# Two-layer adaptive-norm trunk with attention, state-space mixer and squared-ReLU MLP

A Trainium2 kernel in Tile, and a series of changes to it. Each change is traced through the code, then its result is given.

The kernel runs two layers over up to 512 tokens held as eight 128-row feature tiles. Each fp32 operand of the large products is split into a high and a low part, and `mm3` sums three products per 128-row slice in one PSUM bank. Start-up computes the first norm and its modulation; in layer 0, `more_ada` pops further modulation tiles from `todo` between the matmuls, and `ada_bias` then finishes whole ranges of `modcs`. Each layer goes through attention and state-space heads, gated projections merged in `m1` and `mg`, a residual add, and a squared-ReLU MLP in four parts. Dependencies between engines follow from tile accesses, and reuse of a buffer is ordered by the slots of its tag.

## The inputs

The reference program's inputs, by name, type and shape:

~~~text
x: float32 [1, 256, 1024]
c: float32 [1, 1024]
ctx: float32 [1, 256, 1024]
c_ctx: float32 [1024]
ada_w: float32 [2, 1024, 6144]
ada_b: float32 [2, 6144]
norm_mix_g: float32 [2, 1024]
w_in: float32 [2, 1024, 11328]
conv_w: float32 [2, 5, 4096]
conv_b: float32 [2, 4096]
dt_bias_f: float32 [2, 32]
dt_bias_b: float32 [2, 32]
a_log_f: float32 [2, 32]
a_log_b: float32 [2, 32]
ssd_d: float32 [2, 32]
ssd_norm_g: float32 [2, 2048]
lambda_q1: float32 [2, 64]
lambda_k1: float32 [2, 64]
lambda_q2: float32 [2, 64]
lambda_k2: float32 [2, 64]
attn_subln_g: float32 [2, 128]
w_attn_o: float32 [2, 1024, 1024]
w_ssd_o: float32 [2, 2048, 1024]
w_out: float32 [2, 1024, 1024]
norm_mlp_g: float32 [2, 1024]
w_mlp1: float32 [2, 1024, 4096]
w_mlp2: float32 [2, 4096, 1024]
final_norm_g: float32 [1024]
~~~

## The kernel

This version passes the check below. Parts that the changes do not touch are left out, as marked.

~~~python
import math
from contextlib import ExitStack, nullcontext
import numpy as np
import concourse.bass as bass
import concourse.tile as tile
from concourse import mybir
from concourse._compat import with_exitstack
F32 = mybir.dt.float32
F32R = mybir.dt.float32r
BF16 = mybir.dt.bfloat16
I32 = mybir.dt.int32
AF = mybir.ActivationFunctionType
ALU = mybir.AluOpType
AX = mybir.AxisListType
PSUM = bass.MemoryType.PSUM
DRAM = bass.MemoryType.DRAM
P = 128
D = 1024
KD = D // P
SEQ = 256
TOK = 512
NT = 4
DEPTH = 2
G = 8
HPG = 4
HD = 64
KF = 4
NV = 8 + 8 + 16 + 160 + 32 + 16 + 1 + 48
VB = 288
EARLY = (0, 1, 2, 8, "c", "x", 3, "x", 5, 9, 6, -1, 10, -2, 11, -3, 7, 4, -4, 12, -5, 13, -6, 14, -7, 15, -8)
POOLF = ((6, 0), (6, 1), (7, 0), (7, 1))
HDVE = ((6, 1), (7, 0), (7, 1))
LATER = (((6, 0), (9, 1), (10, 0), (10, 1), (-5, 0), (-5, 1)), ((6, 1), (11, 0), (11, 1), (4, 0)), ((7, 0), (4, 1), (12, 0), (-6, 0), (12, 1)),
         ((7, 1), (13, 0), (-7, 0), (13, 1), (-6, 1)), ((14, 0), (14, 1)), ((15, 0), (15, 1), (-7, 1)), (), ())
@with_exitstack
def trunk(ctx, tc, x_in, c_in, c_col, ada_w, wt, wb, pv, rows, consts, fin_g, out):
    nc = tc.nc
    V, A, PE, GP = nc.vector, nc.scalar, nc.tensor, nc.gpsimd
    pool = lambda name, bufs=1, **kw: ctx.enter_context(tc.tile_pool(name=name, bufs=bufs, **kw))
    cp = pool("cp")
    wp = pool("wp")
    hp = pool("hp")
    sp = pool("sp")
    dp = pool("dp", space=DRAM)
    pp = pool("pp", bufs=3, space=PSUM)
    pm = pool("pm", bufs=5, space=PSUM)
    onecol = cp.tile([P, 1], F32, name="onecol")
    V.memset(onecol, 1.0)
    epsc = cp.tile([P, 1], F32, name="epsc")
    V.memset(epsc, 1e-6)
    cact_d = dp.tile([P, 2, D], F32, name="cact_d")
    modcs = []
    for l in range(DEPTH):
        modcs.append(cp.tile([P, 48, 2], F32, name=f"modc{l}"))
    def S_tile(i, n=TOK):
        return sp.tile([P, n], F32, tag=f"S{i}", name=f"S{i}")
    def raw_tile(src, n):
        raw = wp.tile([P, n], F32, tag="raw", name="raw", bufs=3)
        nc.sync.dma_start(raw, src)
        return raw
    def load_w(src, n=D, split=False):
        raw = raw_tile(src, n)
        hi = wp.tile([P, n], F32R, tag="whi", name="whi", bufs=3)
        A.copy(hi, raw)
        lo = wp.tile([P, n], F32R, tag="wlo", name="wlo", bufs=3)
        m = n // 2 if split else n
        GP.tensor_sub(lo[:, :m], raw[:, :m], hi[:, :m].bitcast(F32))
        if split:
            V.tensor_sub(lo[:, m:], raw[:, m:], hi[:, m:].bitcast(F32))
        return hi, lo
    def mm3(ps, w, xs, cols, first=True, last=True):
        hi, lo = w
        c = slice(*cols)
        nk = len(xs)
        for k, (xh, xl) in enumerate(xs):
            ks = slice(k * P, (k + 1) * P)
            PE.matmul(ps[:, c], lhsT=hi[:, ks], rhs=xh[:, c], start=first and k == 0, stop=False)
            PE.matmul(ps[:, c], lhsT=hi[:, ks], rhs=xl[:, c], start=False, stop=False)
            end = PE.matmul(ps[:, c], lhsT=lo[:, ks], rhs=xh[:, c], start=False, stop=last and k == nk - 1)
        return end
    def mm3_outer(pss, ws, xs, cols):
        c = slice(*cols)
        for k, (xh, xl) in enumerate(xs):
            ks = slice(k * P, (k + 1) * P)
            for ps, (hi, lo) in zip(pss, ws):
                PE.matmul(ps[:, c], lhsT=hi[:, ks], rhs=xh[:, c], start=k == 0, stop=False)
                PE.matmul(ps[:, c], lhsT=lo[:, ks], rhs=xh[:, c], start=False, stop=False)
            for ps, (hi, lo) in zip(pss, ws):
                PE.matmul(ps[:, c], lhsT=hi[:, ks], rhs=xl[:, c], start=False, stop=k == KD - 1)
    def rsqrt_small(pl, y, x, shp):
        t = pl.tile(shp, F32, tag="nwt", name="nwt", bufs=2)
        V.tensor_scalar(t.bitcast(I32), x.bitcast(I32), 1, None, op0=ALU.logical_shift_right)
        V.tensor_scalar(y.bitcast(I32), t.bitcast(I32), -1.0, float(0x5F3759DF), op0=ALU.mult, op1=ALU.add)
        V.tensor_scalar(x, x, -0.5, None, op0=ALU.mult)
        for _ in range(3):
            V.tensor_mul(t, y, y)
            V.tensor_mul(t, t, x)
            V.scalar_tensor_tensor(out=y, in0=t, scalar=1.5, in1=y, op0=ALU.add, op1=ALU.mult)
    last_y = [None]
    def traced(engine):
        return next(i for i in reversed(nc.cur_bb.bb.instructions) if i.engine == engine)
    def behind(ins):
        return tc.issue_after(ins.ins) if ins is not None else nullcontext()
    def rstd_cols(pl, parts, T, scale, eps, table=False, mid=None, pin=None):
        nt = T // P
        pss = []
        for t in range(nt):
            pss.append(pm.tile([P, 1], F32, tag="m", name="ps_ss"))
        with behind(pin):
            for i, a in enumerate(parts):
                for t in range(nt):
                    PE.matmul(pss[t], lhsT=a[:, t * P:(t + 1) * P], rhs=onecol, start=i == 0, stop=i == len(parts) - 1)
        if mid:
            mid()
        m = pl.tile([P, nt], F32, tag="nm", name="nm", bufs=2)
        y = pl.tile([P, nt], F32, tag="ny", name="ny", bufs=2)
        if table:
            r = pl.tile([P, nt], F32, tag="nr", name="nr", bufs=2)
            for t in range(nt):
                A.activation(r[:, t:t + 1], pss[t], AF.Sqrt, scale=scale, bias=epsc)
                V.tensor_scalar(m[:, t:t + 1], pss[t], -0.5 * scale, -0.5 * eps, op0=ALU.mult, op1=ALU.add)
            V.reciprocal(y, r)
            V.tensor_mul(r, y, y)
            V.tensor_mul(r, r, m)
            last_y[0] = V.scalar_tensor_tensor(out=y, in0=r, scalar=1.5, in1=y, op0=ALU.add, op1=ALU.mult)
        else:
            for t in range(nt):
                V.tensor_scalar(m[:, t:t + 1], pss[t], scale, eps, op0=ALU.mult, op1=ALU.add)
            rsqrt_small(pl, y, m, [P, nt])
        return y
    def rstd_rows(y, T, pin=None):
        pb = pm.tile([P, T], F32, tag="m", name="ps_bc")
        with behind(pin):
            for t in range(T // P):
                PE.matmul(pb[:, t * P:(t + 1) * P], lhsT=y[:, t:t + 1].to_broadcast([P, P]), rhs=ident,
                          start=True, stop=True)
        return pb
    def rstd_bc(pl, parts, T, scale, eps, table=False, mid=None):
        return rstd_rows(rstd_cols(pl, parts, T, scale, eps, table, mid), T)
    def sumsq(accs, src, T, f):
        if f == 0:
            A.activation(accs, src, AF.Square)
            return [accs]
        sq = t1.tile([P, T], F32, tag="ht", name="sq", bufs=3)
        A.activation(sq, src, AF.Square)
        if f == KD - 1:
            return [accs, sq]
        V.tensor_add(accs, accs, sq)
        return [accs]
    def ada(pl, ca, l, tiles, streams, split=(), load=None):
        for f in tiles:
            raw = (load or raw_tile)(ada_w[l, f], D)
            for s in streams:
                jt = "jka" if f in split else "jkv"
                junk = pl.tile([P, D], BF16, tag=jt, name=jt)
                if f in split:
                    pr = pl.tile([P, D], F32, tag="prod", name="prod", bufs=3)
                    GP.tensor_mul(pr, raw, ca[:, s, :])
                    A.activation(junk, pr, AF.Copy, scale=0.5, accum_out=modcs[l][:, f, s:s + 1])
                else:
                    V.tensor_tensor_reduce(out=junk, in0=raw, in1=ca[:, s, :], scale=0.5, scalar=0.0,
                                           op0=ALU.mult, op1=ALU.add, accum_out=modcs[l][:, f, s:s + 1])
    def ada_bias(l, f0, f1, ns):
        V.tensor_tensor(modcs[l][:, f0:f1, 0:ns], modcs[l][:, f0:f1, 0:ns],
                        pvs[l][:, 241 + f0:241 + f1].unsqueeze(2).to_broadcast([P, f1 - f0, ns]), op=ALU.add)
    def h_tiles():
        hs = []
        for k in range(KD):
            hi = hp.tile([P, TOK], F32R, tag=f"hh{k}", name=f"hh{k}")
            lo = hp.tile([P, TOK], F32R, tag=f"hl{k}", name=f"hl{k}")
            hs.append((hi, lo))
        return hs
    def norm_h(hs, xs, rb, sc, bi, s, k, dve=False):
        a, b = s * SEQ, s * SEQ + SEQ
        hi, lo = hs[k]
        t = t1.tile([P, SEQ], F32, tag="ht", name="ht", bufs=3)
        V.scalar_tensor_tensor(out=t, in0=xs[k][:, a:b], scalar=sc, in1=rb, op0=ALU.mult, op1=ALU.mult)
        if dve:
            A.activation(hi[:, a:b], t, AF.Identity, bias=bi)
            V.scalar_tensor_tensor(out=lo[:, a:b], in0=t, scalar=bi, in1=hi[:, a:b].bitcast(F32), op0=ALU.add, op1=ALU.subtract)
        else:
            A.activation(t, t, AF.Identity, bias=bi)
            A.copy(hi[:, a:b], t)
            GP.tensor_sub(lo[:, a:b], t, hi[:, a:b].bitcast(F32))
    def make_h(pl, hs, xs, rb, aff, bof, s, k, dve=False):
        norm_h(hs, xs, rb, aff[:, k, s:s + 1], bof[:, k, s:s + 1], s, k, dve)
    def affine(l, f0, g0, ns):
        a = npool.tile([P, KD, 2], F32, tag=f"aff{f0}{l}", name=f"aff{f0}{l}")
        V.scalar_tensor_tensor(out=a[:, :, 0:ns], in0=modcs[l][:, f0:f0 + 8, 0:ns], scalar=1.0,
                               in1=pvs[l][:, g0:g0 + 8].unsqueeze(2).to_broadcast([P, KD, ns]), op0=ALU.add, op1=ALU.mult)
        return a
    npool = ctx.enter_context(tc.tile_pool(name="np", bufs=1))
    cst = cp.tile([P, 8 * P + 544], F32, name="cst")
# ... lines 194 to 199 left out
    for l in range(DEPTH):
        pvs.append(cp.tile([P, NV], F32, name=f"pv{l}"))
    fing = cp.tile([P, KD], F32, name="fing")
    def load_consts():
        nc.sync.dma_start(cst[:, P:], consts[:, P:])
        nc.sync.dma_start(pvs[1], pv[1])
        nc.sync.dma_start(fing, fin_g)
    def v_mm(psv, toks, k, hi, lo, r, n):
        xh, xl = hs[k]
        for t in toks:
            ts_ = slice(t * P, (t + 1) * P)
            ps = psv[t]
            PE.matmul(ps[:, :n], lhsT=xh[:, ts_], rhs=hi[:, r], start=k == 0, stop=False)
            PE.matmul(ps[:, :n], lhsT=xl[:, ts_], rhs=hi[:, r], start=False, stop=False)
            end = PE.matmul(ps[:, :n], lhsT=xh[:, ts_], rhs=lo[:, r], start=False, stop=k == KD - 1)
        return end
    def v_ps(t):
        return pm.tile([P, TOK], F32, tag="m", name="ps_v")
    t1 = ctx.enter_context(tc.tile_pool(name="t1", bufs=1))
    first = len(nc.cur_bb.bb.instructions)
    with tc.tile_pool(name="t0", bufs=1) as t0:
        cact = t0.tile([P, 2, D], F32, name="cact")
        orow = t0.tile([1, P], F32, name="orow")
        V.memset(orow, 1.0)
        crs = []
        for s in range(2):
            cr = t0.tile([1, D], F32, name=f"cr{s}")
            nc.sync.dma_start(cr, c_in[s:s + 1, :])
            crs.append(cr)
        ccol = t0.tile([P, KD, 2], F32, name="ccol")
        nc.sync.dma_start(ccol, c_col)
        aws, wvs = {}, {}
        def early(f):
            aws[f] = t0.tile([P, D], F32, tag="eraw", name="eraw", bufs=10)
            nc.sync.dma_start(aws[f], ada_w[0, f])
        def early_w(k):
            wvs[k] = t0.tile([P, 512], F32, tag="wraw", name="wraw", bufs=6)
            nc.sync.dma_start(wvs[k], wb[0, :, k * 512:(k + 1) * 512])
# ... lines 238 to 251 left out
        ro = t0.tile([1, P], F32R, name="ro")
        A.copy(ro, orow)
        cth = t0.tile([P, KD, 2], F32, name="cth")
        warm = t0.tile([P, 1], F32, name="warm")
        pcs = []
        for s in range(2):
            for h in range(2):
                hs_ = slice(h * 512, h * 512 + 512)
                ch = t0.tile([1, 512], F32R, tag="ch", name="ch", bufs=2)
                A.copy(ch, crs[s][:, hs_])
                cl = t0.tile([1, 512], F32R, tag="cl", name="cl", bufs=2)
                V.tensor_sub(cl, crs[s][:, hs_], ch.bitcast(F32))
                pc = pm.tile([P, 512], F32, tag="m", name="ps_c")
# ... lines 265 to 271 left out
        def cact_bc(i):
            s, hs_, pc = pcs[i]
            ct = t0.tile([P, 512], F32, tag="ct", name="ct", bufs=2)
            A.activation(ct, pc, AF.Tanh, scale=0.5)
            V.scalar_tensor_tensor(out=cact[:, s, hs_], in0=ct, scalar=1.0, in1=pc, op0=ALU.add, op1=ALU.mult)
        am, prods = {}, {}
        def am_tile(f):
            if f not in am:
                am[f] = t0.tile([P, 2], F32, name=f"am{f}")
            return am[f]
        def ttr(f, s):
            junk = t0.tile([P, D], BF16, tag="jkv", name="jkv")
            V.tensor_tensor_reduce(out=junk, in0=aws[f], in1=cact[:, s, :], scale=0.5, scalar=0.0,
                                   op0=ALU.mult, op1=ALU.add, accum_out=am_tile(f)[:, s:s + 1])
        def prod(f, s):
            prods[f, s] = t0.tile([P, D], F32, tag="prod", name="prod", bufs=3)
            GP.tensor_mul(prods[f, s], aws[f], cact[:, s, :])
        def pacc(f, s):
            junk = t0.tile([P, D], BF16, tag="jka", name="jka")
            A.activation(junk, prods[f, s], AF.Copy, scale=0.5, accum_out=am_tile(f)[:, s:s + 1])
        def fix(f):
            m = am[f]
            if f < KD:
                V.tensor_scalar(m, m, ab0[:, f:f + 1], None, op0=ALU.add)
            else:
                V.tensor_scalar(m, m, ng0[:, f - KD:f - KD + 1], gb[:, f - KD:f - KD + 1], op0=ALU.mult, op1=ALU.add)
        pa = pp.tile([2, 512], F32, tag="pp", name="ps_ad")
        def shifts(q0, q1):
            for q in range(q0, q1):
                PE.matmul(pa, lhsT=ccol[:, q, :], rhs=aws[q // 2][:, (q % 2) * 512:(q % 2) * 512 + 512],
                          start=q == 0, stop=q == KD - 1)
        acc = t0.tile([P, TOK], F32, name="acc0")
        def square(k):
            if k == 0:
                A.activation(acc, xs[0], AF.Square)
            else:
                sq = t0.tile([P, TOK], F32, tag="sq", name="sq", bufs=3)
                A.activation(sq, xs[k], AF.Square)
                V.tensor_add(acc, acc, sq)
# ... lines 311 to 323 left out
        gb = t0.tile([P, KD], F32, name="gb")
# ... lines 325 to 328 left out
        sh = t0.tile([2, 512], F32, name="sh")
        A.copy(sh, pa)
        pt = pp.tile([P, 4, 2], F32, tag="pp", name="ps_at")
        def shift_cols():
            for f in range(4):
                PE.transpose(pt[:, f, :], sh[:, f * P:(f + 1) * P], ident[0:2, 0:2])
        rb = rstd_bc(t0, [acc], TOK, 1.0 / D, 1e-6, table=True, mid=shift_cols)
        am03 = t0.tile([P, 4, 2], F32, name="am03")
# ... lines 337 to 343 left out
        for k in range(KD):
            hi = wp.tile([P, 512], F32R, tag="whi", name="whi", bufs=3)
            A.copy(hi, wvs[k])
            lo = wp.tile([P, 512], F32R, tag="wlo", name="wlo", bufs=3)
            GP.tensor_sub(lo, wvs[k], hi.bitcast(F32))
            for s in range(2):
                norm_h(hs, xs, rbs2[s], am[8 + k][:, s:s + 1], am[k][:, s:s + 1], s, k, dve=(k, s) in HDVE)
            v_mm(v0, range(NT), k, hi, lo, slice(0, 512), 512)
            for f, s in LATER[k]:
                if f < 0:
                    pacc(-f, s)
                elif (f, s) in POOLF:
                    prod(f, s)
                else:
                    ttr(f, s)
                if s == 1 and (f < 0 or (f, s) not in POOLF):
                    fix(abs(f))
        startup = nc.cur_bb.bb.instructions[first:]
        load_consts()
        nc.sync.dma_start(cact_d, cact)
    prev = {}
    for i in startup:
        if i.engine in prev:
            tc.add_manual_dep(i, prev[i.engine], mybir.DependencyInfo(mybir.DependencyClass.NoSync, mybir.DependencyReason.DATA),
# ... lines 368 to 371 left out
    for l in range(DEPTH):
        full = l < DEPTH - 1
        T = TOK if full else SEQ
        ntq = T // P
        chunks = (2, 3, 0, 1) if full else (0, 1)
        lam_init = 0.8 - 0.6 * math.exp(-0.3 * l)
        widx = [0]
        def next_w(split=False):
            i = widx[0]
            widx[0] += 1
            return load_w(wt[l, i], split=split)
        lay = ExitStack()
        lp = lay.enter_context(tc.tile_pool(name=f"lp{l}", bufs=1))
        pvl = pvs[l]
        nmg, nlg, sng = pvl[:, 0:8], pvl[:, 8:16], pvl[:, 16:32]
        cw, cb, dch, subg = pvl[:, 32:192], pvl[:, 192:224], pvl[:, 224:240], pvl[:, 240:241]
        modc = modcs[l]
        if l:
            x_spill = []
            for k in range(KD):
                d = dp.tile([P, T], F32, tag=f"xd{k}", name=f"xd{k}")
                nc.sync.dma_start(d, xs[k][:, :T])
                x_spill.append(d)
        ph = ExitStack()
        wk = ph.enter_context(tc.tile_pool(name=f"wk{l}", bufs=1))
        dummy = wk.tile([P, 8], F32, name="dummy"); V.memset(dummy, 0.0)
        def tmp(tag="th", bufs=2, n=TOK):
            return wk.tile([P, n], F32, tag=tag, name=tag, bufs=bufs)
        after = ExitStack()
        if l == 0:
            for i in tails.values():
                if i.engine != nc.sync.engine:
                    after.enter_context(tc.issue_after(i))
        rowt = tmp("es", 4)[:, 0:384]
        nc.sync.dma_start(rowt, rows[l])
        lamp = tmp("es", 4)[:, 0:128].rearrange("p (a c) -> p a c", a=2)
        rl = rowt[:, 128:384].rearrange("p (a b c) -> p a b c", a=2, b=2)
        V.tensor_mul(lamp, rl[:, :, 0, :], rl[:, :, 1, :])
        lams = wk.tile([P, 2], F32, name="lams")
        V.tensor_reduce(lams, lamp, axis=AX.X, op=ALU.add)
        A.activation(lams, lams, AF.Exp)
        neglam = wk.tile([P, 1], F32, name="neglam")
        V.scalar_tensor_tensor(out=neglam, in0=lams[:, 1:2], scalar=-lam_init, in1=lams[:, 0:1],
                               op0=ALU.add, op1=ALU.subtract)
        subs = wk.tile([P, 1], F32, name="subs")
# ... lines 417 to 419 left out
        def vtile(t, half):
            vt[t][half] = S_tile(2 * t + half)
            return vt[t][half]
        def v_half0(toks_, after=None):
            v0 = {t: v_ps(t) for t in toks_}
            for k in range(0, KD, 2):
                hi, lo = load_w(wb[l, :, k * 512:(k + 2) * 512], split=True)
                for i in range(2):
                    end = v_mm(v0, toks_, k + i, hi, lo, slice(i * 512, i * 512 + 512), 512)
                if after:
                    after(k // 2, end)
            for t in toks_:
                A.copy(vtile(t, 0), v0[t])
        if l == 0:
            for t in range(NT):
                A.copy(vtile(t, 0), v0[t])
        else:
            n = norms[1]
            v_half0((0, 1), lambda f, end: n.cols(end) if f == 0 else n.rows(end) if f == 1 else n.make(range(4 * f - 8, 4 * f - 4)))
            v_half0((2, 3))
        for j in range(2):
            psv = {t: (pm if t % 2 else pp).tile([P, TOK], F32, tag="m" if t % 2 else "pp", name="ps_v") for t in range(NT)}
# ... lines 442 to 454 left out
        def t256(tag, bufs):
            return tmp(tag, bufs)[:, :NT * 64].rearrange("p (t h) -> p t h", t=NT)
# ... lines 457 to 473 left out
        ea = wk.tile([P, 64], F32, name="ea")
# ... lines 475 to 478 left out
        ecs = wk.tile([P, NT, 64], F32, name="ecs")
        wst = wk.tile([P, NT, 64], F32, name="wst")
        cdec = wk.tile([P, NT, 64], F32, name="cdec")
        for dst, mf, mb in ((ecs, Um, Lm), (wst, SLm, SUm), (cdec, ones, ones)):
            ps = pm.tile([P, NT, 64], F32, tag="m", name="ps_cs")
# ... lines 484 to 487 left out
        for d in range(2):
            ps = pm.tile([P, NT, P], F32, tag="m", name="ps_ct")
# ... lines 490 to 494 left out
            csr = wk.tile([P, NT, P], F32R, name=f"csr{d}")
# ... lines 496 to 498 left out
            lt = wk.tile([P, NT, P], F32R, name=f"lt{d}")
# ... lines 500 to 509 left out
        dt4 = wk.tile([P, NT, 64], F32, name="dt4")
        V.tensor_scalar(dt4, dt, 0.25, None, op0=ALU.mult)
        dch5 = wk.tile([P, 16], F32, name="dch5")
        V.tensor_scalar(dch5, dch, 0.5, None, op0=ALU.mult)
        sng5 = lp.tile([P, 16], F32, name="sng5")
        V.tensor_scalar(sng5, sng, 0.5, None, op0=ALU.mult)
        ssacc = npool.tile([P, TOK], F32, tag="acc", name="ssacc")[:, :T]
        yz_d, att_d = [], []
        def proj(n, split=False, name="ps_p"):
            w = next_w(split)
            ps = pp.tile([P, TOK], F32, tag="pp", name=name)
            mm3(ps, w, hs, (0, n))
            return ps
        def conv_silu(ps, wi, n, tag, bufs):
            ns = n // SEQ
            a = wk.tile([P, TOK], F32, tag=tag, name=tag, bufs=bufs)
# ... lines 526 to 538 left out
        def mixer(g, x2, b2, c2, qts):
            half, hc = g // 4, (g % 4) * P
            s0a = wk.tile([P, 4], F32, tag="s0a", name="s0a", bufs=2)
            ssa = wk.tile([P, 4], F32, tag="ssa", name="ssa", bufs=2)
            osb = wk.tile([P, 4, P], F32, tag="osb", name="osb", bufs=1)
# ... lines 544 to 546 left out
            def span(t):
                return (0, TOK) if t < 2 else (SEQ, SEQ)
            def scores(t):
                koff, nk = span(t)
                es = []
                mx = wk.tile([P, 4], F32, tag="mx", name="mx", bufs=4)
                for c in range(2):
                    ps = pm.tile([P, TOK], F32, tag="m", name="ps_sc")
# ... lines 555 to 571 left out
            def atr(t):
                koff, nk = span(t)
                pt = pm.tile([P, TOK], F32, tag="m", name="ps_at")
                for kt in range(nk // P):
                    PE.transpose(pt[:, kt * P:(kt + 1) * P], ets[t][:, kt * P:(kt + 1) * P], ident)
                aT = tmp("aT", 2)
                A.copy(aT[:, :nk], pt[:, :nk])
                ats[t] = aT
            def pvm(t):
                koff, nk = span(t)
                po = pm.tile([P, P], F32, tag="m", name="ps_o")
                for kt in range(nk // P):
                    PE.matmul(po, lhsT=ats[t][:, kt * P:(kt + 1) * P], rhs=vt[kt + koff // P][half][:, hc:hc + P],
                              start=kt == 0, stop=kt == nk // P - 1)
                A.activation(osb[:, t, :], po, AF.Square, accum_out=ssa[:, t:t + 1])
                A.copy(osb[:, t, :], po)
            def onorm():
                n = slice(0, ntq)
                y = wk.tile([P, 4], F32, tag="ya", name="ya", bufs=2)
                V.scalar_tensor_tensor(out=s0a[:, n], in0=s0a[:, n], scalar=1e-6, in1=s0a[:, n], op0=ALU.mult, op1=ALU.mult)
                V.scalar_tensor_tensor(out=s0a[:, n], in0=ssa[:, n], scalar=1.0 / P, in1=s0a[:, n], op0=ALU.mult, op1=ALU.add)
                rsqrt_small(wk, y[:, n], s0a[:, n], [P, ntq])
                for t in tq:
                    A.activation(osb[:, t, :], osb[:, t, :], AF.Copy, scale=y[:, t:t + 1])
            def oT():
                pt = pm.tile([P, TOK], F32, tag="m", name="ps_oT")
                for t in tq:
                    PE.transpose(pt[:, t * P:(t + 1) * P], osb[:, t, :], ident)
                if g % 2 == 0:
                    att_d.append(dp.tile([P, 2, T], F32, tag=f"att{g // 2}", name=f"att{g // 2}"))
                ao = tmp("yz", 1)
                A.activation(ao[:, :T], pt[:, :T], AF.Copy, scale=subs)
                nc.sync.dma_start(att_d[g // 2][:, g % 2, :], ao[:, :T])
            xtok = wk.tile([P, NT, 2 * P], F32, tag="xtok", name="xtok")
            btok = wk.tile([P, NT, P], F32, tag="btok", name="btok")
# ... lines 607 to 609 left out
            ysb = wk.tile([P, ntq, HPG, HD], F32, tag="ysb", name="ysb")
            y1 = wk.tile([P, 2, T], F32, tag="y1", name="y1")
            def toks():
                for i in range(2):
                    pt = pm.tile([P, NT, P], F32, tag="m", name="ps_xt")
                    for t in range(NT):
                        PE.transpose(pt[:, t, :], x2[i][:, t * P:(t + 1) * P], ident)
                    A.mul(xtok[:, :, i * P:(i + 1) * P], pt, 0.5)
                pt = pm.tile([P, NT, P], F32, tag="m", name="ps_bt")
                for t in range(NT):
                    PE.transpose(pt[:, t, :], b2[:, t * P:(t + 1) * P], ident)
                A.mul(btok, pt, 0.5)
            def xdec(t, d):
                xd = wk.tile([P, HPG, HD], F32, tag="xd", name="xd", bufs=2)
                V.tensor_tensor(xd, xtok[:, t, :].rearrange("p (h e) -> p h e", h=HPG),
                                wst[:, t, hf if d == 0 else hb].unsqueeze(2).to_broadcast([P, HPG, HD]), op=ALU.mult)
                xds[t, d] = xd
            def state(t, d, nxt):
                ps = pm.tile([P, HPG, HD], F32, tag="m", name="ps_st")
                PE.matmul(ps, lhsT=btok[:, t, :], rhs=xds[t, d], start=True, stop=True)
                hh = hf if d == 0 else hb
                if nxt not in Hs:
                    Hs[nxt] = wk.tile([P, 2, HPG, HD] if nxt < 2 else [P, HPG, HD], F32, tag=f"H{nxt}", name=f"H{nxt}")
                H = Hv(nxt, d)
                if t == (2, 3)[d]:
                    A.copy(H, ps)
                else:
                    V.tensor_tensor(H, Hv(t, d), cdec[:, t, hh].unsqueeze(2).to_broadcast([P, HPG, HD]), op=ALU.mult)
                    V.tensor_add(H, H, ps)
            def Hv(t, d):
                return Hs[t][:, d] if t < 2 else Hs[t]
            def rbuild(t):
                for d in range(2):
                    R = wk.tile([P, HPG, P], F32R, tag="R", name="R", bufs=4)
                    for h in range(HPG):
                        GP.tensor_scalar(R[:, h, :], csrs[d][:, t, :].bitcast(F32), ind[:, 4 * g + h:4 * g + h + 1], 1.0,
                                         op0=ALU.mult, op1=ALU.mult)
                    Rs.setdefault(t, []).append(R)
            def cbm(t):
                tk = slice(t * P, (t + 1) * P)
                pcb = pm.tile([P, P], F32, tag="m", name="ps_cb")
                PE.matmul(pcb, lhsT=b2[:, tk], rhs=c2[:, tk], start=True, stop=True)
                cbu = wk.tile([P, P], F32, tag="cbu", name="cbu", bufs=2)
                V.tensor_mul(cbu, pcb, Um)
                cbl = wk.tile([P, P], F32, tag="cbl", name="cbl", bufs=2)
                V.tensor_mul(cbl, pcb, Lm)
                M = wk.tile([P, HPG, P], F32, tag="M", name="M", bufs=2)
# ... lines 657 to 661 left out
            def seg(t):
                E = wk.tile([P, HPG, P], F32, tag="E", name="E", bufs=1)
                pss = []
                for d in range(2):
                    pse = pm.tile([P, HPG, P], F32, tag="m", name="ps_sg")
                    PE.matmul(pse, lhsT=lts[d][:, t, :], rhs=Rs[t][d], start=True, stop=True)
                    pss.append(pse)
                A.copy(E, pss[0])
                V.tensor_tensor(E, E, pss[1], op=ALU.min)
                A.activation(E, E, AF.Exp)
                V.tensor_mul(Ms[t], Ms[t], E)
            def ych(t):
                tk = slice(t * P, (t + 1) * P)
                M = Ms[t]
                py = pm.tile([P, 2, P], F32, tag="m", name="ps_y")
# ... lines 677 to 681 left out
                pz = pm.tile([P, 2, HPG, HD], F32, tag="m", name="ps_z")
# ... lines 683 to 695 left out
            def yout():
                yd = dp.tile([P, 2, T], F32, tag=f"yz{g}", name=f"yz{g}")
                for i in range(2):
                    pt = pm.tile([P, TOK], F32, tag="m", name="ps_yT")
# ... lines 700 to 740 left out
        def step():
            for gen in list(live):
                if next(gen, 0) == 0:
                    live.remove(gen)
        def rope(raw, qk):
# ... lines 746 to 751 left out
            q0 = wk.tile([P, 2, TOK], F32R, tag="q0", name="q0")
            q1 = wk.tile([P, 2, TOK], F32R, tag="q1", name="q1")
            kl = wk.tile([P, TOK], F32R, tag="kl", name="kl")
# ... lines 755 to 763 left out
        def zproj(g):
            z2s[g] = []
            for i in range(2):
                step()
                ps = proj(T)
                t = tmp()
                A.activation(t[:, :T], ps[:, :T], AF.Tanh, scale=0.5)
                z = wk.tile([P, T], F32, tag=f"z2{i}", name=f"z2{i}")
                V.scalar_tensor_tensor(out=z, in0=t[:, :T], scalar=1.0, in1=ps[:, :T], op0=ALU.add, op1=ALU.mult)
                z2s[g].append(z)
        for g in range(G):
# ... lines 775 to 783 left out
            qk = wk.tile([P, 2, TOK], F32, tag="qk", name="qk", bufs=1)
# ... lines 785 to 807 left out
        hpool = late.enter_context(tc.tile_pool(name=f"hpool{l}", bufs=1))
        todo = []
        if full:
            lt_pool = late.enter_context(tc.tile_pool(name="late", bufs=1))
            cact = lt_pool.tile([P, 2, D], F32, name="cact2")
# ... lines 813 to 815 left out
        def late_raw(src, n):
            raw = lt_pool.tile([P, n], F32, tag="araw", name="araw", bufs=2)
            nc.sync.dma_start(raw, src)
            return raw
        def more_ada(n=1):
            for _ in range(min(n, len(todo))):
                al, f, st = todo.pop(0)
                with tc.issue_after(traced(V.engine)):
                    ada(lt_pool, cact, al, (f,), st, load=late_raw)
        gp = ExitStack()
        gpool = gp.enter_context(tc.tile_pool(name=f"gp{l}", bufs=2))
        yp = gp.enter_context(tc.tile_pool(name=f"yp{l}", bufs=1))
        def pair_split(r, dst, scale):
            for i in range(2):
                rv = r[:, i * T:(i + 1) * T]
                if scale is not None:
                    V.tensor_scalar(rv, rv, scale[:, i:i + 1], None, op0=ALU.mult)
                hi, lo = dst(i)
                A.copy(hi, rv)
                (V if i == 0 else GP).tensor_sub(lo, rv, hi.bitcast(F32))
                yield hi, lo
        def big(tag, k):
            hi = yp.tile([P, T], F32R, tag=f"{tag}h{k}", name=f"{tag}h{k}")
            lo = yp.tile([P, T], F32R, tag=f"{tag}l{k}", name=f"{tag}l{k}")
            return hi, lo
        def spilled(src):
            if full:
                return raw_tile(src, 2 * T)
            r = yp.tile([P, 2 * T], F32, tag="yraw", name="yraw", bufs=3)
            nc.sync.dma_start(r, src)
            return r
        def yz_load(j):
            r = spilled(yz_d[j].rearrange("p a t -> p (a t)"))
            return pair_split(r, lambda i: big("B" if j < 4 else "A", (2 * j + i) % 8), sng5[:, 2 * j:2 * j + 2])
        tgs, att, yzs = [], [], []
        for f in range(KD):
            ps = proj(T, not full)
            t = yp.tile([P, T], F32, name=f"gs{f}")
            A.activation(t, ps[:, :T], AF.Tanh, scale=0.5)
            tgs.append(t)
            if f % 2:
# ... lines 857 to 860 left out
        ycol = rstd_cols(lp, [ssacc], T, 0.25 / 2048.0, 1e-6, table=True)
        for f in range(KD):
            w = next_w(not full)
            pa = pp.tile([P, TOK], F32, tag="pp", name="ps_ao")
            end = mm3(pa, w, att, (0, T))
# ... lines 866 to 869 left out
            if f == 4:
                rbs = rstd_rows(ycol, T, pin=end)
                for i in range(KD):
                    V.scalar_tensor_tensor(out=tgs[i], in0=tgs[i], scalar=1.0, in1=rbs, op0=ALU.add, op1=ALU.mult)
        mg = []
        for q in range(2):
            for f in range(KD):
                pa = pp.tile([P, TOK], F32, tag="pp", name="ps_so")
                mm3(pa, next_w(not full), yzs[8 * q:8 * q + 8], (0, T))
                t = gpool.tile([P, T], F32, tag="gt", name="gt")
                V.tensor_mul(t, tgs[f], pa[:, :T])
                if q == 0 or f < 5:
                    more_ada()
                if q == 0:
                    GP.tensor_add(m1[f], m1[f], t)
                    if f < 4:
                        yzs += yz_load(4 + f)
                else:
                    V.tensor_add(t, t, m1[f])
                    hi, lo = big("B", f)
                    A.copy(hi, t)
                    V.tensor_sub(lo, t, hi.bitcast(F32))
                    mg.append((hi, lo))
        if full:
            ada_bias(0, 16, 40, 2)
        segs = [(0, 0, SEQ)] + ([(1, SEQ, TOK)] if full else [])
        ns = len(segs)
        mod2h = lp.tile([P, KD, ns], F32, name="mod2h")
        V.tensor_scalar(mod2h, modc[:, 16:24, 0:ns], 0.5, None, op0=ALU.mult)
        aff2 = affine(l, 32, 8, ns)
        ml = ExitStack()
        xs = []
        for f in range(KD):
            xt = S_tile(f, T)
            nc.sync.dma_start(xt, x_spill[f])
            xs.append(xt)
        hs = h_tiles()
        w0 = widx[0]
        def resid(racc, s, gate, xs_in, tag, after=None):
            a, b = s * SEQ, s * SEQ + SEQ
            acc = racc[:, a:b]
            parts = None
            for f in range(KD):
                w = next_w(True)
                ps = pp.tile([P, TOK], F32, tag="pp", name=tag)
                end = mm3(ps, w, xs_in, (a, b))
                if after:
                    after(f, end)
                V.scalar_tensor_tensor(out=xs[f][:, a:b], in0=ps[:, a:b], scalar=gate[:, f, s:s + 1], in1=xs[f][:, a:b],
                                       op0=ALU.mult, op1=ALU.add)
                parts = sumsq(acc, xs[f][:, a:b], SEQ, f)
            return parts
        class Norm:
            def __init__(self, parts, s, aff, bof):
                self.parts, self.s, self.aff, self.bof = parts, s, aff, bof
            def cols(self, end=None):
                self.y = rstd_cols(t1, self.parts, SEQ, 1.0 / D, 1e-6, table=True, pin=end)
            def rows(self, end=None):
                self.rb = rstd_rows(self.y, SEQ, pin=end)
            def make(self, ks, dve=False):
                for k in ks:
                    make_h(t1, hs, xs, self.rb, self.aff, self.bof, self.s, k, dve and k % 2 == 0)
            def hidden(self, f, end):
                if f == 0:
                    self.cols(end)
                elif f == 1:
                    self.rows(end)
                else:
                    self.make(((0, 1), (2,), (3,), (4,), (5,), (6, 7))[f - 2])
        norms = []
        racc = npool.tile([P, TOK], F32, tag="acc", name="racc")[:, :T]
        for s in range(ns):
            widx[0] = w0
            norms.append(Norm(resid(racc, s, mod2h, mg, "ps_out", norms[0].hidden if s else None), s, aff2, modc[:, 24:32, :]))
        if not full:
            norms[0].cols()
            norms[0].rows()
            norms[0].make(range(KD), True)
        gp.close()
        mp = ml.enter_context(tc.tile_pool(name=f"mp{l}", bufs=1))
        for q in range(KF):
            rs = []
            pss = {}
            nsplit = 4 if q == 0 and full else 0
            w0 = widx[0]
            for j in range(nsplit):
                pss[j] = (pp if j < 3 else pm).tile([P, TOK], F32, tag="pp" if j < 3 else "m", name="ps_h")
                end = mm3(pss[j], next_w(True), hs, (0, SEQ))
                if j == 0:
                    norms[1].cols(end)
                elif j == 1:
                    norms[1].rows(end)
                else:
                    norms[1].make(range(4 * j - 8, 4 * j - 4), True)
            widx[0] = w0
            if q == 0:
                if not full:
                    pss = {j: pp.tile([P, TOK], F32, tag="pp", name="ps_h") for j in range(2)}
                mm3_outer([pss[j] for j in range(2)], [next_w(True) for _ in range(2)], hs, (SEQ, TOK) if full else (0, SEQ))
            for j in range(8):
                if j < 2 and q == 0:
                    ps = pss[j]
                elif j < nsplit:
                    ps = pss[j]
                    mm3(ps, next_w(True), hs, (SEQ, TOK))
                else:
                    ps = proj(T, not full)
                r = mp.tile([P, T], F32, tag="r", name="r", bufs=3)
                V.tensor_scalar(r, ps[:, :T], 0.0, None, op0=ALU.max)
                V.tensor_mul(r, r, ps[:, :T])
                hi = mp.tile([P, TOK], F32R, tag=f"rh{j}", name=f"rh{j}", bufs=2)
                lo = mp.tile([P, TOK], F32R, tag=f"rl{j}", name=f"rl{j}", bufs=2)
                A.copy(hi[:, :T], r)
                V.tensor_sub(lo[:, :T], r, hi[:, :T].bitcast(F32))
                rs.append((hi, lo))
                if 4 <= j < 7 if q == 0 else True:
                    more_ada()
            if full and q == 0:
                ada_bias(0, 40, 48, 2)
            if q < KF - 1:
                for f in range(KD):
                    w = next_w(not full)
                    ps = pp.tile([P, TOK], F32, tag="pp", name="ps_m2")
                    mm3(ps, w, rs, (0, T))
                    for s, a, b in segs:
                        V.scalar_tensor_tensor(out=xs[f][:, a:b], in0=ps[:, a:b], scalar=modc[:, 40 + f, s:s + 1],
                                               in1=xs[f][:, a:b], op0=ALU.mult, op1=ALU.add)
                    more_ada()
            else:
                if full:
                    ada_bias(1, 0, 16, 2)
                    ada_bias(1, 16, 48, 1)
                    aff1 = affine(1, 8, 0, 2)
                    hs = h_tiles()
                w0 = widx[0]
                xgs = [] if full else [mp.tile([P, 2, T], F32, name=f"xg{j}") for j in range(4)]
                def scaled(f, end):
                    if f:
                        A.activation(xgs[(f - 1) // 2][:, (f - 1) % 2, :], xs[f - 1], AF.Copy, scale=fing[:, f - 1:f])
                norms = []
                racc = npool.tile([P, TOK], F32, tag="acc", name="racc")[:, :T]
                for s in range(ns):
                    widx[0] = w0
                    hook = norms[0].hidden if s else None if full else scaled
                    n = Norm(resid(racc, s, modc[:, 40:48, :], rs, "ps_m2", hook), s,
                             aff1 if full else None, modcs[1][:, 0:8, :])
                    norms.append(n)
        if not full:
            norms[0].cols()
            norms[0].rows()
            rb = mp.tile([P, T], F32, name="rbf")
            A.copy(rb, norms[0].rb)
            for j in (3, 2, 0, 1):
                for i in (1, 0):
                    f = 2 * j + i
                    xg = xgs[j][:, i, :]
                    if f == 7:
                        V.scalar_tensor_tensor(out=xg, in0=xs[f], scalar=fing[:, f:f + 1], in1=norms[0].rb, op0=ALU.mult, op1=ALU.mult)
                    elif j == 0:
                        GP.tensor_mul(xg, xg, rb)
                    else:
                        V.tensor_mul(xg, xg, norms[0].rb)
                (nc.sync if j in (3, 0) else nc.scalar).dma_start(out[:, 2 * j:2 * j + 2, :], xgs[j])
# ... lines 1033 to 1035 left out
def _tiles(w):
    kt, n = w.shape[0] // P, w.shape[1] // P
    return w.reshape(kt, P, n, P).transpose(2, 1, 0, 3)
def _layout(inp):
    f = lambda a: np.ascontiguousarray(np.asarray(a))
    inp = {k: np.asarray(v) for k, v in inp.items()}
    cols = lambda a: a.reshape(-1, P).T
    arr = {}
    xc = np.concatenate([inp["x"][0], inp["ctx"][0]], 0)
# ... lines 1045 to 1093 left out
    arr["consts"] = f(np.concatenate([m.astype(np.float32) for m in masks]
                                     + [np.tile(cs, (4, 1)), np.concatenate([-sn, sn, -sn, sn], 0), np.tile(np.eye(32), (4, 1))]
# ... lines 1096 to 1098 left out
_ORDER = ["x_in", "c_in", "c_col", "ada_w", "wt", "wb", "pv", "rows", "consts", "fin_g"]
def kernel(**inputs):
    import concourse.bacc as bacc
    from concourse.bass_utils import run_bass_kernel_spmd
    arr = _layout(inputs)
    nc = bacc.Bacc("TRN2", target_bir_lowering=False, num_devices=1)
    args = [nc.dram_tensor(n, arr[n].shape, mybir.dt.from_np(arr[n].dtype), kind="ExternalInput").ap() for n in _ORDER]
    out = nc.dram_tensor("out", (P, KD, SEQ), F32, kind="ExternalOutput").ap()
    with tile.TileContext(nc) as tc:
        trunk(tc, *args, out)
    r = run_bass_kernel_spmd(nc, [arr], core_ids=[0])
    o = r.results[0]["out"]
    return np.ascontiguousarray(o.transpose(1, 0, 2).reshape(D, SEQ).T)[None]
~~~

## The check

Each version is built for the chip and then run in the instruction-level simulator with its race detector on. The run must end, and the outputs must be finite and agree with the reference within bounds. A version can fail by a data race (a PSUM bank conflict among them), a semaphore race, a deadlock, NaN or inf, wrong values, a read of memory that it has not written, or a refusal by the build. The simulator fills memory that was never written with NaN and refuses most reads of bytes that still belong to an earlier tile. Tile gives a tile its slot at its first write; tiles of one tag take their slots in the order in which the code first writes them, while other ready work may be reordered; a deadlock over slots is found when the kernel is built.

## Change 1, to the kernel above

~~~diff
--- before.py
+++ after.py
@@ -394,7 +394,6 @@
                 x_spill.append(d)
         ph = ExitStack()
         wk = ph.enter_context(tc.tile_pool(name=f"wk{l}", bufs=1))
-        dummy = wk.tile([P, 8], F32, name="dummy"); V.memset(dummy, 0.0)
         def tmp(tag="th", bufs=2, n=TOK):
             return wk.tile([P, n], F32, tag=tag, name=tag, bufs=bufs)
         after = ExitStack()
@@ -858,7 +857,7 @@
                 r = spilled(att_d[j].rearrange("p a t -> p (a t)"))
                 att += pair_split(r, lambda i: big('A', 2 * j + i), None)
             more_ada()
-        ycol = rstd_cols(lp, [ssacc], T, 0.25 / 2048.0, 1e-6, table=True)
+        ycol = rstd_cols(lp, [ssacc], T, 0.25 / 2048.0, 1e-6)
         for f in range(KD):
             w = next_w(not full)
             pa = pp.tile([P, TOK], F32, tag="pp", name="ps_ao")
~~~

The change deletes the `dummy` tile with its memset, and computes `ycol` through `rsqrt_small` instead of the `AF.Sqrt` path of `rstd_cols`. Two things are to be checked: whether every line that remains can do without `dummy` and without the `last_y[0]` that this call used to set, and whether `rsqrt_small` leaves in `ycol` the reciprocal root of the scaled `ssacc` sums to sufficient accuracy.

The deleted line `dummy = wk.tile([P, 8], F32, name="dummy"); V.memset(dummy, 0.0)` holds the tile and its writer together, and the printed code names `dummy` only there; `wk` shrinks by one tag of 32 bytes per partition. `last_y[0]` is assigned in the `table` branch. The start-up call of `rstd_bc` with `table=True` takes that branch ahead of both layers, and `Norm.cols` takes it again, so the list holds an instruction, not `None`, when a layer starts.

In the other branch `m` becomes `scale` times the sum plus 1e-6, which is positive. The shift and `0x5F3759DF` give a seed within about 3.4 %. The Trainium skill's VectorE page has integers computed in fp32, exact only below 2^24; near 2^30 that shifts the seed by about 2e-5.

Three steps of `y * (1.5 - 0.5 * m * y * y)` take the error from 3.4e-2 to 1.8e-3, to 4.7e-6, and below fp32 rounding. `lp` trades two `nr` slots for two `nwt` slots of equal shape, and `rstd_rows` reads a finished `ycol`.

Verdict: it passes the check.

Result: the version passed the check.

## Change 2, on top of change 1

~~~diff
--- before.py
+++ after.py
@@ -114,18 +114,17 @@
             mid()
         m = pl.tile([P, nt], F32, tag="nm", name="nm", bufs=2)
         y = pl.tile([P, nt], F32, tag="ny", name="ny", bufs=2)
+        for t in range(nt):
+            V.tensor_scalar(m[:, t:t + 1], pss[t], scale, eps, op0=ALU.mult, op1=ALU.add)
         if table:
             r = pl.tile([P, nt], F32, tag="nr", name="nr", bufs=2)
-            for t in range(nt):
-                A.activation(r[:, t:t + 1], pss[t], AF.Sqrt, scale=scale, bias=epsc)
-                V.tensor_scalar(m[:, t:t + 1], pss[t], -0.5 * scale, -0.5 * eps, op0=ALU.mult, op1=ALU.add)
+            A.activation(r, m, AF.Sqrt)
+            V.tensor_scalar(m, m, -0.5, None, op0=ALU.mult)
             V.reciprocal(y, r)
             V.tensor_mul(r, y, y)
             V.tensor_mul(r, r, m)
             last_y[0] = V.scalar_tensor_tensor(out=y, in0=r, scalar=1.5, in1=y, op0=ALU.add, op1=ALU.mult)
         else:
-            for t in range(nt):
-                V.tensor_scalar(m[:, t:t + 1], pss[t], scale, eps, op0=ALU.mult, op1=ALU.add)
             rsqrt_small(pl, y, m, [P, nt])
         return y
     def rstd_rows(y, T, pin=None):
@@ -877,9 +876,8 @@
                 mm3(pa, next_w(not full), yzs[8 * q:8 * q + 8], (0, T))
                 t = gpool.tile([P, T], F32, tag="gt", name="gt")
                 V.tensor_mul(t, tgs[f], pa[:, :T])
-                if q == 0 or f < 5:
+                if q == 0 or (f < 3):
                     more_ada()
-                if q == 0:
                     GP.tensor_add(m1[f], m1[f], t)
                     if f < 4:
                         yzs += yz_load(4 + f)
@@ -927,7 +925,7 @@
                 self.rb = rstd_rows(self.y, SEQ, pin=end)
             def make(self, ks, dve=False):
                 for k in ks:
-                    make_h(t1, hs, xs, self.rb, self.aff, self.bof, self.s, k, dve and k % 2 == 0)
+                    make_h(t1, hs, xs, self.rb, self.aff, self.bof, self.s, k, dve and k % 2)
             def hidden(self, f, end):
                 if f == 0:
                     self.cols(end)
@@ -961,14 +959,8 @@
                 else:
                     norms[1].make(range(4 * j - 8, 4 * j - 4), True)
             widx[0] = w0
-            if q == 0:
-                if not full:
-                    pss = {j: pp.tile([P, TOK], F32, tag="pp", name="ps_h") for j in range(2)}
-                mm3_outer([pss[j] for j in range(2)], [next_w(True) for _ in range(2)], hs, (SEQ, TOK) if full else (0, SEQ))
             for j in range(8):
-                if j < 2 and q == 0:
-                    ps = pss[j]
-                elif j < nsplit:
+                if j < nsplit:
                     ps = pss[j]
                     mm3(ps, next_w(True), hs, (SEQ, TOK))
                 else:
@@ -981,7 +973,7 @@
                 A.copy(hi[:, :T], r)
                 V.tensor_sub(lo[:, :T], r, hi[:, :T].bitcast(F32))
                 rs.append((hi, lo))
-                if 4 <= j < 7 if q == 0 else True:
+                if 3 <= j < 6 if q == 0 else j < 7:
                     more_ada()
             if full and q == 0:
                 ada_bias(0, 40, 48, 2)
@@ -1001,10 +993,11 @@
                     aff1 = affine(1, 8, 0, 2)
                     hs = h_tiles()
                 w0 = widx[0]
-                xgs = [] if full else [mp.tile([P, 2, T], F32, name=f"xg{j}") for j in range(4)]
+                xgs = {}
                 def scaled(f, end):
                     if f:
-                        A.activation(xgs[(f - 1) // 2][:, (f - 1) % 2, :], xs[f - 1], AF.Copy, scale=fing[:, f - 1:f])
+                        xgs[f - 1] = xg = mp.tile([P, T], F32, name=f"xg{f - 1}")
+                        A.activation(xg, xs[f - 1], AF.Copy, scale=fing[:, f - 1:f])
                 norms = []
                 racc = npool.tile([P, TOK], F32, tag="acc", name="racc")[:, :T]
                 for s in range(ns):
@@ -1018,17 +1011,14 @@
             norms[0].rows()
             rb = mp.tile([P, T], F32, name="rbf")
             A.copy(rb, norms[0].rb)
-            for j in (3, 2, 0, 1):
-                for i in (1, 0):
-                    f = 2 * j + i
-                    xg = xgs[j][:, i, :]
-                    if f == 7:
-                        V.scalar_tensor_tensor(out=xg, in0=xs[f], scalar=fing[:, f:f + 1], in1=norms[0].rb, op0=ALU.mult, op1=ALU.mult)
-                    elif j == 0:
-                        GP.tensor_mul(xg, xg, rb)
-                    else:
-                        V.tensor_mul(xg, xg, norms[0].rb)
-                (nc.sync if j in (3, 0) else nc.scalar).dma_start(out[:, 2 * j:2 * j + 2, :], xgs[j])
+            for f in (7, 0, 3, 1, 2, 5, 4, 6):
+                if f == 7:
+                    V.scalar_tensor_tensor(out=xs[f], in0=xs[f], scalar=fing[:, f:f + 1], in1=norms[0].rb, op0=ALU.mult, op1=ALU.mult)
+                elif f in (0, 2):
+                    GP.tensor_mul(xgs[f], xgs[f], rb)
+                else:
+                    V.tensor_mul(xgs[f], xgs[f], norms[0].rb)
+                nc.sync.dma_start(out[:, f, :], xgs.get(f, xs[f]))
         ml.close()
         late.close()
         lay.close()
~~~

The change reworks the `AF.Sqrt` path of `rstd_cols`, the `more_ada` conditions, the `m1` accumulation, the first MLP matmuls and the final output tiles. Two things are to be checked: whether `mg` receives one pair for each `f` in `range(KD)`, each summing both `q` halves, and whether the `more_ada` calls write every `modcs` column before `ada_bias` reads it.

With `if q == 0:` deleted, `GP.tensor_add(m1[f], m1[f], t)` and `yz_load(4 + f)` stand under `if q == 0 or (f < 3):`, and `else:` pairs with that. At `q == 1`, `f` 0, 1 and 2 take the loading branch, so `mg` gets five pairs, and `yz_load(4)` to `yz_load(6)` run a second time.

The second `yz_load(4)` needs tag `Ah0` of `yp`, one slot. It is held by `yzs[8]`, which `mm3(pa, ..., yzs[8:16], ...)` reads in all eight `q == 1` trips. Its `A.copy(hi, rv)` waits, so its `raw` tile stays held; trips 1 and 2 do the same with `Ah2` and `Ah4`. That takes all three `raw` slots. Trip 3's `next_w` loads through `raw` too and gets none, so its matmuls never run, and they are readers that keep the old `Ah0` held. The circle closes at build.

The `more_ada` place is faulty as well: `f < 3` drops two calls ahead of `ada_bias(0, 40, 48, 2)` and `j < 7` three behind it, where 43 are left for layer 1's 48 columns. That read and the short `mg` would only show in a run.

Verdict: it deadlocks.

Result: the version deadlocked.

~~~text
DeadlockException: Deadlock detected!
Tile S3_8724 (needed by I-8725, InstDMACopy from kernel.py::901) is waiting for a slot of tag 'S3' (without tag= or offset=, a tile's tag is its name) of pool 'sp' (bufs=1); all of that tag's slots are held by S3_6997.
Tile S4_8726 (needed by I-8727, InstDMACopy from kernel.py::901) is waiting for a slot of tag 'S4' (without tag= or offset=, a tile's tag is its name) of pool 'sp' (bufs=1); all of that tag's slots are held by S4_7066.
Tile S5_8728 (needed by I-8729, InstDMACopy from kernel.py::901) is waiting for a slot of tag 'S5' (without tag= or offset=, a tile's tag is its name) of pool 'sp' (bufs=1); all of that tag's slots are held by S5_7121.
[cut]
~~~

## Change 3, to the kernel above

~~~diff
--- before.py
+++ after.py
@@ -1010,26 +1010,15 @@
                 racc = npool.tile([P, TOK], F32, tag="acc", name="racc")[:, :T]
                 for s in range(ns):
                     widx[0] = w0
-                    hook = norms[0].hidden if s else None if full else scaled
-                    n = Norm(resid(racc, s, modc[:, 40:48, :], rs, "ps_m2", hook), s,
+                    n = Norm(resid(racc, s, modc[:, 40:48, :], rs, "ps_m2", norms[0].hidden if s else None), s,
                              aff1 if full else None, modcs[1][:, 0:8, :])
                     norms.append(n)
         if not full:
             norms[0].cols()
             norms[0].rows()
-            rb = mp.tile([P, T], F32, name="rbf")
-            A.copy(rb, norms[0].rb)
-            for j in (3, 2, 0, 1):
-                for i in (1, 0):
-                    f = 2 * j + i
-                    xg = xgs[j][:, i, :]
-                    if f == 7:
-                        V.scalar_tensor_tensor(out=xg, in0=xs[f], scalar=fing[:, f:f + 1], in1=norms[0].rb, op0=ALU.mult, op1=ALU.mult)
-                    elif j == 0:
-                        GP.tensor_mul(xg, xg, rb)
-                    else:
-                        V.tensor_mul(xg, xg, norms[0].rb)
-                (nc.sync if j in (3, 0) else nc.scalar).dma_start(out[:, 2 * j:2 * j + 2, :], xgs[j])
+            for f in range(KD):
+                V.scalar_tensor_tensor(out=xs[f], in0=xs[f], scalar=fing[:, f:f + 1], in1=norms[0].rb, op0=ALU.mult, op1=ALU.mult)
+                nc.sync.dma_start(out[:, f, :], xs[f])
         ml.close()
         late.close()
         lay.close()
~~~

The change drops the `scaled` hook and the `rb` copy, and forms each output in place in `xs[f]` on the vector engine, with one DMA per `f`. Two things are to be checked: whether the `xgs` tiles, still requested from `mp` but never written, are acceptable to the build, and whether each `out[:, f, :]` receives `xs[f]` scaled exactly once by `fing` and `norms[0].rb`.

For `l == 1` the list of four `mp.tile([P, 2, T], F32, ...)` is still evaluated, 2 KiB per partition each, and `rbf` with its 1 KiB is no longer requested, so `mp` asks for less than in the kernel. A tile takes its slot at its first write. These four have no write and no read, so they hold nothing, nothing waits for them, and no unwritten byte is used. `scaled` is defined but no longer passed; `resid` receives `None` at `s == 0` and skips `after`.

In layer 1 `xs[f]` is an `S_tile(f, T)` with `T` = 256, the width of `out[:, f, :]`. `resid` makes its last residual update, then `sumsq` squares it. The new instruction both reads and writes `xs[f]`, so it is ordered behind that update and that square, and the DMA behind it.

Each `f` from 0 to 7 gets one `scalar_tensor_tensor`: `xs[f]` times `fing[:, f:f + 1]`, times `norms[0].rb`. `rb` is the only PSUM tensor input, which the Trainium skill's PSUM page allows. Scaling `xs[f]` touches neither the finished `rb` nor another `f`, so each output is scaled once.

Verdict: it passes the check.

Result: the version passed the check.

## Change 4, on top of change 1

~~~diff
--- before.py
+++ after.py
@@ -46,8 +46,6 @@
     pm = pool("pm", bufs=5, space=PSUM)
     onecol = cp.tile([P, 1], F32, name="onecol")
     V.memset(onecol, 1.0)
-    epsc = cp.tile([P, 1], F32, name="epsc")
-    V.memset(epsc, 1e-6)
     cact_d = dp.tile([P, 2, D], F32, name="cact_d")
     modcs = []
     for l in range(DEPTH):
@@ -78,15 +76,6 @@
             PE.matmul(ps[:, c], lhsT=hi[:, ks], rhs=xl[:, c], start=False, stop=False)
             end = PE.matmul(ps[:, c], lhsT=lo[:, ks], rhs=xh[:, c], start=False, stop=last and k == nk - 1)
         return end
-    def mm3_outer(pss, ws, xs, cols):
-        c = slice(*cols)
-        for k, (xh, xl) in enumerate(xs):
-            ks = slice(k * P, (k + 1) * P)
-            for ps, (hi, lo) in zip(pss, ws):
-                PE.matmul(ps[:, c], lhsT=hi[:, ks], rhs=xh[:, c], start=k == 0, stop=False)
-                PE.matmul(ps[:, c], lhsT=lo[:, ks], rhs=xh[:, c], start=False, stop=False)
-            for ps, (hi, lo) in zip(pss, ws):
-                PE.matmul(ps[:, c], lhsT=hi[:, ks], rhs=xl[:, c], start=False, stop=k == KD - 1)
     def rsqrt_small(pl, y, x, shp):
         t = pl.tile(shp, F32, tag="nwt", name="nwt", bufs=2)
         V.tensor_scalar(t.bitcast(I32), x.bitcast(I32), 1, None, op0=ALU.logical_shift_right)
@@ -114,18 +103,17 @@
             mid()
         m = pl.tile([P, nt], F32, tag="nm", name="nm", bufs=2)
         y = pl.tile([P, nt], F32, tag="ny", name="ny", bufs=2)
+        for t in range(nt):
+            V.tensor_scalar(m[:, t:t + 1], pss[t], scale, eps, op0=ALU.mult, op1=ALU.add)
         if table:
             r = pl.tile([P, nt], F32, tag="nr", name="nr", bufs=2)
-            for t in range(nt):
-                A.activation(r[:, t:t + 1], pss[t], AF.Sqrt, scale=scale, bias=epsc)
-                V.tensor_scalar(m[:, t:t + 1], pss[t], -0.5 * scale, -0.5 * eps, op0=ALU.mult, op1=ALU.add)
+            A.activation(r, m, AF.Sqrt)
+            V.tensor_scalar(m, m, -0.5, None, op0=ALU.mult)
             V.reciprocal(y, r)
             V.tensor_mul(r, y, y)
             V.tensor_mul(r, r, m)
             last_y[0] = V.scalar_tensor_tensor(out=y, in0=r, scalar=1.5, in1=y, op0=ALU.add, op1=ALU.mult)
         else:
-            for t in range(nt):
-                V.tensor_scalar(m[:, t:t + 1], pss[t], scale, eps, op0=ALU.mult, op1=ALU.add)
             rsqrt_small(pl, y, m, [P, nt])
         return y
     def rstd_rows(y, T, pin=None):
@@ -877,9 +865,8 @@
                 mm3(pa, next_w(not full), yzs[8 * q:8 * q + 8], (0, T))
                 t = gpool.tile([P, T], F32, tag="gt", name="gt")
                 V.tensor_mul(t, tgs[f], pa[:, :T])
-                if q == 0 or f < 5:
+                if q == 0 or (f < 3):
                     more_ada()
-                if q == 0:
                     GP.tensor_add(m1[f], m1[f], t)
                     if f < 4:
                         yzs += yz_load(4 + f)
@@ -927,7 +914,7 @@
                 self.rb = rstd_rows(self.y, SEQ, pin=end)
             def make(self, ks, dve=False):
                 for k in ks:
-                    make_h(t1, hs, xs, self.rb, self.aff, self.bof, self.s, k, dve and k % 2 == 0)
+                    make_h(t1, hs, xs, self.rb, self.aff, self.bof, self.s, k, dve and k % 2)
             def hidden(self, f, end):
                 if f == 0:
                     self.cols(end)
@@ -961,14 +948,8 @@
                 else:
                     norms[1].make(range(4 * j - 8, 4 * j - 4), True)
             widx[0] = w0
-            if q == 0:
-                if not full:
-                    pss = {j: pp.tile([P, TOK], F32, tag="pp", name="ps_h") for j in range(2)}
-                mm3_outer([pss[j] for j in range(2)], [next_w(True) for _ in range(2)], hs, (SEQ, TOK) if full else (0, SEQ))
             for j in range(8):
-                if j < 2 and q == 0:
-                    ps = pss[j]
-                elif j < nsplit:
+                if j < nsplit:
                     ps = pss[j]
                     mm3(ps, next_w(True), hs, (SEQ, TOK))
                 else:
@@ -981,7 +962,7 @@
                 A.copy(hi[:, :T], r)
                 V.tensor_sub(lo[:, :T], r, hi[:, :T].bitcast(F32))
                 rs.append((hi, lo))
-                if 4 <= j < 7 if q == 0 else True:
+                if 3 <= j < 6 if q == 0 else j < 7:
                     more_ada()
             if full and q == 0:
                 ada_bias(0, 40, 48, 2)
@@ -1001,10 +982,11 @@
                     aff1 = affine(1, 8, 0, 2)
                     hs = h_tiles()
                 w0 = widx[0]
-                xgs = [] if full else [mp.tile([P, 2, T], F32, name=f"xg{j}") for j in range(4)]
+                xgs = {}
                 def scaled(f, end):
                     if f:
-                        A.activation(xgs[(f - 1) // 2][:, (f - 1) % 2, :], xs[f - 1], AF.Copy, scale=fing[:, f - 1:f])
+                        xgs[f - 1] = xg = mp.tile([P, T], F32, name=f"xg{f - 1}")
+                        A.activation(xg, xs[f - 1], AF.Copy, scale=fing[:, f - 1:f])
                 norms = []
                 racc = npool.tile([P, TOK], F32, tag="acc", name="racc")[:, :T]
                 for s in range(ns):
@@ -1018,17 +1000,14 @@
             norms[0].rows()
             rb = mp.tile([P, T], F32, name="rbf")
             A.copy(rb, norms[0].rb)
-            for j in (3, 2, 0, 1):
-                for i in (1, 0):
-                    f = 2 * j + i
-                    xg = xgs[j][:, i, :]
-                    if f == 7:
-                        V.scalar_tensor_tensor(out=xg, in0=xs[f], scalar=fing[:, f:f + 1], in1=norms[0].rb, op0=ALU.mult, op1=ALU.mult)
-                    elif j == 0:
-                        GP.tensor_mul(xg, xg, rb)
-                    else:
-                        V.tensor_mul(xg, xg, norms[0].rb)
-                (nc.sync if j in (3, 0) else nc.scalar).dma_start(out[:, 2 * j:2 * j + 2, :], xgs[j])
+            for f in (7, 0, 3, 1, 2, 5, 4, 6):
+                if f == 7:
+                    V.scalar_tensor_tensor(out=xs[f], in0=xs[f], scalar=fing[:, f:f + 1], in1=norms[0].rb, op0=ALU.mult, op1=ALU.mult)
+                elif f in (0, 2):
+                    GP.tensor_mul(xgs[f], xgs[f], rb)
+                else:
+                    V.tensor_mul(xgs[f], xgs[f], norms[0].rb)
+                nc.sync.dma_start(out[:, f, :], xgs.get(f, xs[f]))
         ml.close()
         late.close()
         lay.close()
~~~

The change removes `epsc` and `mm3_outer`, and reworks the `rstd_cols` root, the `more_ada` conditions, the `m1` accumulation and the per-`f` output tiles. Two things are to be checked: whether the `more_ada` calls drain `todo` before each `ada_bias` reads `modcs`, and whether `GP.tensor_add` into `m1[f]` runs only at `q == 0`, with every `f` at `q == 1` appending to `mg`.

`more_ada()` pops one entry and fills one `f` of one layer. The `ps_so` loop now calls it 8 + 3 times where the version it starts from has 8 + 5. Behind `ada_bias(0, 40, 48, 2)` there are 8, then 7 + 8 twice, then 7 calls: 45, of which two pop layer 0's last entries and 43 are left for the 48 columns of `modcs[1]` that `ada_bias` reads. `todo` is not drained, but that read needs a run, and the build comes first.

The accumulation now sits under `if q == 0 or (f < 3):`. At `q == 1` with `f` 0 to 2 it adds into `m1[f]` again, skips `mg.append`, and calls `yz_load(4 + f)` again. In layer 0 `spilled` takes a `raw` slot for each; the tag has three, shared with `load_w`. Each `raw` is released only after `A.copy(hi, rv)` into a new `Ah` tile.

The new `Ah0` waits for the single slot held by `yzs[8]`, read by the matmuls of every `q == 1` trip. After trip 2 the reloads hold all three `raw` slots. Trip 3's weights wait for `raw`, its matmuls wait for the weights, and `yzs[8]` waits for those matmuls: a closed circle.

Verdict: it deadlocks.

Result: the version deadlocked.

~~~text
DeadlockException: Deadlock detected!
Tile S3_8722 (needed by I-8723, InstDMACopy from kernel.py::890) is waiting for a slot of tag 'S3' (without tag= or offset=, a tile's tag is its name) of pool 'sp' (bufs=1); all of that tag's slots are held by S3_6995.
Tile S4_8724 (needed by I-8725, InstDMACopy from kernel.py::890) is waiting for a slot of tag 'S4' (without tag= or offset=, a tile's tag is its name) of pool 'sp' (bufs=1); all of that tag's slots are held by S4_7064.
Tile S5_8726 (needed by I-8727, InstDMACopy from kernel.py::890) is waiting for a slot of tag 'S5' (without tag= or offset=, a tile's tag is its name) of pool 'sp' (bufs=1); all of that tag's slots are held by S5_7119.
[cut]
~~~
